# A change to a kernel

A Trainium2 kernel in raw Bass. Each change is traced through the code before it is run; then its result is given, and at the end why.

## The inputs

From the reference program:

~~~python
D_MODEL = 1024
BATCH = 1
SEQ = 256
DEPTH = 2
HEAD_DIM = 64
MOBA_HEADS = 8
MOBA_BLOCK = 256
MOBA_TOPK = 3
SB_HEADS = 8
MLA_HEADS = 8
MLA_Q_LORA = 256
MLA_KV_LORA = 128
MLA_NOPE = 64
MLA_ROPE = 32
MLA_V = 64
MLA_QK = MLA_NOPE + MLA_ROPE
ROPE_THETA = 500000.0
PARTIAL_ROT = HEAD_DIM // 4
Q_BLOCK = 128
D_FF = 2816
N_BRANCH = 3
BRANCH_W = 512
N_SUB = 3
EPS = 1e-6
MOBA_W = MOBA_HEADS * HEAD_DIM
SB_W = SB_HEADS * HEAD_DIM
SPLIT_1 = 3 * MOBA_W
SPLIT_2 = SPLIT_1 + 3 * SB_W
SPLIT_3 = SPLIT_2 + MLA_Q_LORA
SPLIT_4 = SPLIT_3 + MLA_KV_LORA
SPLIT_5 = SPLIT_4 + MLA_ROPE
N_IN = SPLIT_5 + N_BRANCH * D_MODEL
ROPE_THETA_2 = 10000.0
NORM_EPS = 1e-6
BIG = 1e9
NSA_HEADS = 8
NSA_KV_GROUPS = 2
NSA_HEADS_PER_GROUP = NSA_HEADS // NSA_KV_GROUPS
CMP_BLOCK = 32
CMP_STRIDE = 16
CMP_HIDDEN = 256
SLC_BLOCK = 64
SLC_TOPK = 16
WINDOW = 512
NSA_WIDTH = NSA_HEADS * HEAD_DIM
NSA_KV_WIDTH = NSA_KV_GROUPS * HEAD_DIM
DIFF_HEADS = 4
DIFF_QK_WIDTH = DIFF_HEADS * 2 * HEAD_DIM
def setup_inputs(seed=0):
    out = dict(first_inputs(seed))
    for name, value in second_inputs(seed + 1).items():
        if name != "x":
            out[name + "_2"] = value
    return out
def setup_inputs(seed=0):
    import zlib
    import numpy as np
    out = dict(_drawn_inputs(seed))
    spreads = {}
    factors = {'mla_q_norm': 4.281,
     'cmp_pos_k_2': 25.289,
     'cmp_k_w2_2': 2.675,
     'cmp_pos_v_2': 5.178,
     'diff_lq1_2': 4.712,
     'diff_lk1_2': 8.0,
     'diff_lq2_2': 3.483,
     'diff_lk2_2': 8.0,
     'diff_subln_2': 4.208,
     'sgu_norm_2': 8.0,
     'b_merge_2': 8.0,
     'sgu_b_2': 3.443,
     'ffn_norm_2': 2.92}
    for name, (base, spread) in spreads.items():
        noise = np.random.default_rng([zlib.crc32(name.encode()), seed]).standard_normal(out[name].shape)
        drawn = base * np.exp(spread * noise) if base else spread * noise
        out[name] = __import__('jax').numpy.asarray(drawn.astype(out[name].dtype))
    for name, factor in factors.items():
        out[name] = (out[name] * factor).astype(out[name].dtype)
    return out
~~~

## The kernel

This version passes the check below. Parts that the changes do not touch are left out, as marked.

~~~python
import math
from collections import Counter
from contextlib import ExitStack, contextmanager
import numpy as np
import concourse.bass as bass
from concourse import mybir
F32 = mybir.dt.float32
F32R = mybir.dt.float32r
I32 = mybir.dt.int32
ALU = mybir.AluOpType
ACT = mybir.ActivationFunctionType
AX = mybir.AxisListType
P = 128
S = 256
D = 1024
KD = D // P
DEPTH = 2
FF = 2816
HD = 64
HEADS = 8
NJ = FF // 256
TW = 2048
RING = 3
EPS = 1e-6
NEG = -1e30
MLA_NOPE, MLA_ROPE = 64, 32
MLA_QK = MLA_NOPE + MLA_ROPE
C_CMP, N_CMP = 32, (S - 32) // 16 + 1
G = 2
FFN_TILES = 3 * NJ
MIX1_TILES = 39
MIX2_TILES = 42
B1_TILES = 2 * FFN_TILES + MIX1_TILES
B2_TILES = MIX2_TILES + FFN_TILES
N_TILES = DEPTH * (B1_TILES + B2_TILES)
ADA_PER_SUB = 24
ADA_UNITS = DEPTH * 3 * ADA_PER_SUB
CONSTS = {}
_at = 0
for _name, _w in [("ident", 128), ("inv1024", 128), ("negmask", 256), ("cmask", 30), ("cmask01", 30),
                  ("invf", 1), ("rsign", 1), ("eps", 1), ("lam_init", 4)]:
    CONSTS[_name] = (_at, _at + _w)
    _at += _w
N_CONST = _at
N_MATRICES = CONSTS["invf"][0]
BLOCK1 = {}
_at = 0
for _name, _w in [("neg_lower", 128), ("neg_ones", 128),
                  ("inv256", 128), ("inv128", 128), ("negmask_sb", 384)]:
    BLOCK1[_name] = (_at, _at + _w)
    _at += _w
N_BLOCK1 = _at
BLOCK2 = {}
_at = 0
for _name, _w in [("inv128", 128), ("b_merge", 24), ("subln", 1), ("sgu_norm", 4),
                  ("lvec", 256), ("sgu_b", 512), ("sgu_wT", 512), ("w2k", 256), ("w2v", 128), ("pos", 32)]:
    BLOCK2[_name] = (_at, _at + _w)
    _at += _w
N_BLOCK2 = _at
PAR1 = {}
_at = 0
for _name, _w in [("ada_b", 72), ("norm_pre", 24), ("norm_post", 24), ("b_gate", 24), ("q_norm", 2), ("kv_norm", 1)]:
    PAR1[_name] = (_at, _at + _w)
# ... lines 64 to 70 stand in the diff
    37, "g_chunks": 22, "gates": 12, "gt_ready": 2, "gu_free": 22, "gb_ready": 22, "ga_ready": 22, "ub_ready": 22, "ua_ready": 22, "h_ready": 27, "hh_ready": 3, "hi_ready":
    105, "kr_ready": 1, "l_ready": 8, "lo_ready": 105, "m_free": 6, "merges": 6, "mh_ready": 2, "ml_ready": 2,
    "o_ready": 24, "p_ready": 16, "pairs": 12, "part_ready": 8, "pj_out": 37, "pt_ready": 16, "r_ready": 8,
    "raw_full0": 35, "raw_full1": 35, "raw_full2": 35, "rope_done": 9, "rot_in0": 1, "rot_in1": 1, "rot_in2": 1, "rot_in3": 1,
    "rot_kr": 1, "rot_mla0": 1, "rot_mla1": 1, "rot_mla2": 1, "rot_mla3": 1, "rstd_ready": 1,
    "s_ready": 16, "sil_ready": 22, "sm_ready": 16, "sp_ready": 8, "sq_ready": 2, "stat_ready": 1,
    "bank_done": 8, "t2_ready": 27, "t_ready": 16, "tile_used": 105, "w_ready": 8, "x_ready": 9, "y_ready":
    12, "yhi_ready": 12, "z_ready": 8, "zm_ready": 8,
    "bsq_ready": 12,
    "ga_rms": 3,
    "gb_rms": 3,
    "x_rms": 6,
    "xsq_ready": 3,
    "u_ready": 9,
    "u1_ready": 3,
    "tr_ready": 12,
    "gcol_ready": 3,
    "grow_out": 3,
    "mods_ready": 3}
LAYER2 = {
    "a_ready": 11, "aux_out": 5, "aux_ready": 5, "cl_ready": 1, "cp_ready": 1, "cs_ready": 1, "ct_out": 1,
    "ct_ready": 2, "cx_ready": 1, "e_ready": 24, "fills": 32, "g_chunks": 11, "gates": 12, "gh_pre": 1,
    "gh_ready": 1, "gl_ready": 1, "gu_free": 11, "gb_ready": 11, "ga_ready": 11, "ub_ready": 11, "ua_ready": 11, "h_ready": 16, "hi_ready": 75, "hx_ready": 2,
    "lam_exp": 1, "lam_pre": 1, "lo_ready": 75, "m_free": 6, "merges": 6, "mh_ready": 2, "mix_done": 1,
    "ml_ready": 2, "o_ready": 20, "odt_ready": 4, "oh_ready": 4, "ol_ready": 1, "p_ready": 20, "pairs": 8,
    "part_ready": 2, "pj_out": 32, "pt_ready": 20, "raw_full0": 25, "raw_full1": 25, "raw_full2": 25,
    "rope_done": 8, "rot_in0": 2, "rot_in1": 2, "rot_in2": 2, "rot_in3": 2, "rstd_ready": 2, "s_ready": 24, "sg_ready": 1, "sil_ready": 11,
    "sm_ready": 24, "sq_ready": 2, "stat_ready": 2, "bank_done": 5, "t2_ready": 16, "t_ready": 20,
    "tile_used": 75, "ug_ready": 1, "vq_ready": 1, "vr_ready": 1, "vs_ready": 1, "vsum_ready": 1, "wt_ready":
    1, "x_ready": 6, "xb32_ready": 2, "xb_ready": 2, "y_ready": 8, "yhi_ready": 4,
    "xsq_ready": 2,
    "x_rms": 4,
    "u_ready": 6,
    "u1_ready": 2,
    "tr_ready": 8,
    "mods_ready": 1}
FFN_BODY = {"a_ready": 2, "g_chunks": 2, "gu_free": 2, "gb_ready": 2, "ga_ready": 2, "ub_ready": 2, "ua_ready": 2, "hi_ready": 6, "lo_ready": 6, "raw_full0": 2, "raw_full1": 2,
            "raw_full2": 2, "sil_ready": 2, "tile_used": 6}
ADA_BESIDE_1 = {"ada_used": 6, "ada_full0": 3, "ada_full1": 3}
ADA_BESIDE_2 = {"ada_used": 4, "ada_full0": 2, "ada_full1": 2}
class Tally:
    def __init__(self, eng, sems):
        self.eng, self.sems, self.n, self.loops = eng, sems, Counter(), []
    def value(self, name, n):
        v = n * UNIT.get(name, 1)
        for turn, per in self.loops:
            if per.get(name):
                v = turn * (per[name] * UNIT.get(name, 1)) + v
        return v
    def counts(self, name):
        self.n[name] += 1
        return self.sems[name], UNIT.get(name, 1)
    def next(self, name, k=1):
        self.n[name] += k
        return self.sems[name], self.value(name, self.n[name])
    def nth(self, name, n):
        assert n >= 1, (name, n)
        return self.sems[name], self.value(name, n)
    @contextmanager
    def loop(self, count, per):
        before = Counter(self.n)
        with self.eng.Fori(0, count) as turn:
            self.loops.append((turn, per))
            yield turn
            self.loops.pop()
        for name in set(self.n) | set(per):
            made = self.n[name] - before[name]
            assert made in (0, per.get(name, 0)), (name, made)
            if made or not self.loops:
                self.n[name] = before[name] + per.get(name, 0) * count
def build(nc, w, ada, xin, cin, posin, const_in, block1_in, par1_in, block2_in, norms2_in, final_in, out):
    ctx = ExitStack()
    with ctx:
        def sb(name, shape, dt=F32):
            return ctx.enter_context(nc.sbuf_tensor(name, [P] + list(shape), dt))
        raw = sb("raw", [RING, TW])
        whi = sb("whi", [RING, TW], F32R)
        wlo = sb("wlo", [RING, TW], F32R)
        x = sb("x", [2, D])
        hx = sb("hx", [2, KD, S], F32R)
# ... lines 151 to 158 left out
        merged = sb("merged", [KD, S])
        set_a = sb("set_a", [20, S])
# ... lines 161 to 164 left out
        rstd = sb("rstd", [2, S])
# ... lines 166 to 181 left out
        nmax = sb("nmax", [2, 2])
        esum = sb("esum", [2, 2])
        rsum = sb("rsum", [2, 2])
        gts = sb("gts", [2, 24])
        kcT = sb("kcT", [30])
        vcm = sb("vcm", [2, HD])
        cml = sb("cml", [3, 16])
        lam = sb("lam", [8])
        gate_b = sb("gate_b", [24])
        idle = sb("idle", [384], F32R)
        spare = sb("spare", [1])
        ps = ctx.enter_context(nc.psum_tensor("ps", [P, 8, 512], F32))
        def c(name, rows=P):
            a, b = CONSTS[name]
            return const[0:rows, a:b]
        def c1(name):
            a, b = BLOCK1[name]
            return blk[:, a:b]
        def c2(name):
            a, b = BLOCK2[name]
            return blk[:, a:b]
        def p1(name, i=0, n=None):
            a, b = PAR1[name]
            return par1[:, a + i:a + i + n] if n else par1[:, a:b]
        sq = set_a[:, 0:8, :]
        res = set_a[:, 0:8, :].rearrange("p (t c) s -> p t (c s)", t=2)
        unit_x = set_a[:, 8:16, :].rearrange("p (t c) s -> p t (c s)", t=2)
        g_row = set_b[:, 4:8, :].rearrange("p c s -> p (c s)")
        h32 = merged
        HI_BY_SCALAR = 5
        H_BANK = (6, 7, 0, 1)
        ACROSS = ((0, 0), (1, 0), (0, 1), (1, 1))
        ALONG = ((0, 0), (0, 1), (1, 0), (1, 1))
        final_row = adat[:, 0, :]
        ident = c("ident")
        stat = ps[:, 6, :].rearrange("p (c s) -> p c s", c=2)
        names = ["raw_full0", "raw_full1", "raw_full2", "hi_ready", "lo_ready", "tile_used",
                 "ada_full0", "ada_full1", "ada_used", "c_ready", "block1_over", "gt_ready", "first_used",
                 "x_ready", "sq_ready", "bank_done", "bsq_ready", "ga_rms", "gb_rms", "xsq_ready", "x_rms", "u_ready", "u1_ready", "tr_ready",
                 "gcol_ready", "grow_out", "mods_ready", "stat_ready", "t2_ready", "hh_ready", "h_ready",
                 "sil_ready", "gu_free", "a_ready", "gb_ready", "ga_ready", "ub_ready", "ua_ready",
                 "pj_out", "rope_done", "rot_in0", "rot_in1", "rot_in2", "rot_in3", "rot_kr",
                 "rot_mla0", "rot_mla1", "rot_mla2", "rot_mla3",
                 "s_ready", "sm_ready", "e_ready", "p_ready", "t_ready", "pt_ready", "o_ready",
                 "yhi_ready", "y_ready",
                 "z_ready", "zm_ready", "l_ready", "sp_ready", "r_ready", "arg_ready", "w_ready",
                 "kr_ready", "m_free", "mh_ready", "ml_ready",
                 "aux_ready", "aux_out", "xb_ready", "cl_ready", "cs_ready", "cx_ready", "cp_ready",
                 "ct_ready", "ct_out", "rstd_ready", "vsum_ready", "ug_ready", "vr_ready", "oh_ready", "ol_ready",
                 "vs_ready", "sg_ready", "gh_pre", "gh_ready", "gl_ready", "lam_pre", "lam_exp",
                 "ang_ready", "tab_ready", "mix_done", "part_ready",
                 "xb32_ready", "hx_ready", "vq_ready", "odt_ready", "wt_ready"]
        sems = {n: ctx.enter_context(nc.semaphore(n)) for n in names}
        s_load = ctx.enter_context(nc.semaphore("s_load"))
        s_x = ctx.enter_context(nc.semaphore("s_x"))
        s_first = [ctx.enter_context(nc.semaphore(f"s_first{i}")) for i in range(16)]
        s_c = ctx.enter_context(nc.semaphore("s_c"))
        s_idle = ctx.enter_context(nc.semaphore("s_idle"))
        s_const = ctx.enter_context(nc.semaphore("s_const"))
        s_pos = ctx.enter_context(nc.semaphore("s_pos"))
        s_blk1 = ctx.enter_context(nc.semaphore("s_blk1"))
        s_blk2 = ctx.enter_context(nc.semaphore("s_blk2"))
        s_fnorm = ctx.enter_context(nc.semaphore("s_fnorm"))
        s_final = ctx.enter_context(nc.semaphore("s_final"))
        s_out = ctx.enter_context(nc.semaphore("s_out"))
        block = ctx.enter_context(nc.Block())
        def q_moba(h, lo, hi):
            return set_a[64 * (h % 2):64 * (h % 2) + 64, h // 2, lo:hi]
        def k_moba(h, lo, hi):
            return set_a[64 * (h % 2):64 * (h % 2) + 64, 4 + h // 2, lo:hi]
        va = set_a[:, 8:12, :].rearrange("p (t c) s -> p t (c s)", t=2)
        vb = set_b[:, 8:12, :].rearrange("p (t c) s -> p t (c s)", t=2)
        vm = set_a[:, 16:20, :].rearrange("p (t c) s -> p t (c s)", t=2)
        def q_sb(h, lo, hi):
            return set_b[64 * (h % 2):64 * (h % 2) + 64, h // 2, lo:hi]
        def k_sb(h, lo, hi):
            return set_b[64 * (h % 2):64 * (h % 2) + 64, 4 + h // 2, lo:hi]
        def q_mla(h, lo, hi):
            return set_a[0:MLA_QK, h, lo:hi]
        def k_mla(h, lo, hi):
            return set_a[0:MLA_QK, 8 + h, lo:hi]
        rot_k = [merged[:, 2 * i:2 * i + 2, :] for i in range(4)]
        rot_kr = merged[64:96, 6, :]
        rot_mla = [set_a[64:96, 8 + 2 * i:10 + 2 * i, :] for i in range(4)]
        rot_sb = [set_a[:, 16:18, :], set_a[:, 18:20, :], rstd[:, :, :], set_a[:, 16:18, :]]
        pos_in = bufC[:, 0, 0:S].bitcast(I32)
        cq_raw = set_a[:, 12:15, :]
        kr = merged[64:96, 7, :]
        gs = ff[:, :, :]
        a32 = ff[:, 2:4, :]
        last_gates = set_b[:, 0:4, :]
        gate_sum = set_b[:, 0:2, :]
        up_sum = set_b[:, 2:4, :]
        x2 = set_a[:, 16:20, :].rearrange("p (i g) s -> p i g s", i=2)
        v_slc = set_a[:, 12:14, :]
        v_win = set_a[:, 14:16, :]
        def nsa_head(u):
            return 2 * (u // 4) + u % 2
        def nsa_branch(u):
            return u % 4 // 2
        def q_nsa(u, lo, hi):
            h = nsa_head(u)
            return set_a[64 * (h % 2):64 * (h % 2) + 64, 4 + h // 2, lo:hi]
        def k_nsa(u, lo, hi):
            h = nsa_head(u)
            return set_a[64 * (h % 2):64 * (h % 2) + 64, 8 + 2 * nsa_branch(u) + h // 4, lo:hi]
        pcT = merged[0:N_CMP, :, :].rearrange("p a (b t) -> p (a b) t", b=2)
        od = set_a[:, 8:12, :]
        odt = set_a[:, 12:16, :]
        sq_od = set_a[:, 16:20, :]
        u_act = set_a[:, 0:4, :]
        vg = set_a[:, 4:8, :].rearrange("p (t c) s -> p t (c s)", t=2)
        hid = [bufC[0:32, i, 0:256] for i in range(2)]
        gT = bufC[0:32, 1, 0:256]
        xb32 = [t[:, :, :].rearrange("p a b -> p (a b)")[:, 0:480] for t in (bufA, bufB)]
        xhi = [smallhi[:, :], yhi[:, 1, :, :].rearrange("p a s -> p (a s)")]
        xlo = [smalllo[:, :], ylo[:, 1, :, :].rearrange("p a s -> p (a s)")]
        hidT = [bufA[:, 1, 128 + 64 * i:192 + 64 * i].rearrange("p (a b) -> p a b", a=2)[:, :, 0:30] for i in range(2)]
        early = adat[:, :, :].rearrange("p a (c s) -> p (a c) s", s=S)
        late = cact[:, :].rearrange("p (c s) -> p c s", s=S)
        def gates_at(n, half):
            return early[:, 4 * half:4 * half + 4, :] if n == 1 else late if (n, half) == (2, 1) else gs
        cmpl = bufB[:, 0, 0:240]
        first_ada = [raw[:, 1 + i // 2, (i % 2) * D:(i % 2 + 1) * D] for i in range(4)]
        first_ada += [t.rearrange("p a s -> p (a s)") for t in
                      (set_b[:, 0:4, :], set_b[:, 4:8, :], set_b[:, 8:12, :], set_a[:, 16:20, :],
                       merged[:, 0:4, :], merged[:, 4:8, :], ff[:, :, :])]
        first_ada += [adat[:, 0, :], adat[:, 1, :]]
        first_ada += [first_ada[2], first_ada[3], first_ada[4]]
        class Instance:
            def __init__(self, q, k, units, scale, turns, values, pair_units, rows, double_turn, fused=False,
                         halves=True):
                self.q, self.k, self.units, self.scale = q, k, units, scale
                self.turns, self.values, self.pair_units = turns, values, pair_units
                self.rows, self.double_turn, self.fused = rows, double_turn, fused
                self.halves = halves
        def head_values(v, h, kb):
            return v[:, kb, HD * h:HD * h + HD]
        moba = Instance(q_moba, k_moba, 8, HD ** -0.5, 8, lambda u, kb: head_values(va, u, kb), 2,
                        lambda u: (64 * (u % 2), 64 * (u % 2) + 64), True)
        mla = Instance(q_mla, k_mla, 8, MLA_QK ** -0.5, 8, lambda u, kb: head_values(vm, u, kb), 2,
                       lambda u: (64 * (u % 2), 64 * (u % 2) + 64), False, halves=False)
        stick = Instance(q_sb, k_sb, 8, 1.0, 0, lambda u, kb: head_values(vb, u, kb), 2,
                         lambda u: (64 * (u % 2), 64 * (u % 2) + 64), False)
        nsa = Instance(q_nsa, k_nsa, 16, HD ** -0.5, 16,
                       lambda u, kb: (v_slc, v_win)[nsa_branch(u)][:, kb, 128 + HD * (u // 8):128 + HD * (u // 8) + HD], 4,
                       lambda u: (64 * (u % 2), 64 * (u % 2) + 64), True)
        diff = Instance(q_sb, k_sb, 8, HD ** -0.5, 4, lambda u, kb: vb[:, kb, 128 * u:128 * u + 128], 1,
                        lambda u: (0, 128), False, fused=True)
        @block.sync
        def _(sp):
            sp.dma_start(cact[:, :], cin.partition_broadcast(P)).then_inc(s_c, 16)
            for i in (0, 3):
                sp.dma_start(first_ada[i], ada[i]).then_inc(s_first[i], 16)
            sp.dma_start(raw[:, 0, :], w[0]).then_inc(sems["raw_full0"], 16)
            for i in (6, 9, 12):
                sp.dma_start(first_ada[i], ada[i]).then_inc(s_first[i], 16)
            for i in (13, 14, 15):
                sp.wait_ge(sems["first_used"], i - 10)
                sp.dma_start(first_ada[i], ada[i]).then_inc(s_first[i], 16)
            for j, used in ((1, 2), (2, 15)):
                sp.wait_ge(sems["first_used"], used)
                sp.dma_start(raw[:, j, :], w[j]).then_inc(sems[f"raw_full{j}"], 16)
            T = Tally(sp, sems)
            def load(at, j):
                sp.dma_start(raw[:, j, :], w[bass.ds(at, 1), :, :].rearrange("a p n -> p (a n)"))\
                    .then_inc(sems[f"raw_full{j}"], 16)
            def load_ffn(first):
                with sp.Fori(0, NJ) as turn:
                    for j in range(RING):
                        sp.wait_ge(sems["lo_ready"], first + turn * RING + j + 1)
                        load(first + turn * RING + (RING + j), j)
            def load_mixer(first, tiles, beside):
                for k in range(tiles):
                    sp.wait_ge(sems["lo_ready"], first + k + 1)
                    load(first + (k + RING), k % RING)
                    beside(k)
            def exchange(dst, src, heads, half, ready):
                for head in heads:
                    for a, b in ((head, head + half), (head + half, head)):
                        sp.dma_start(dst[a:a + half], src[b:b + half]).then_inc(sems[ready], 16)
            def taken(n):
                sp.wait_ge(*T.nth("pj_out", T.n["pj_out"] + n))
            def beside_block1(k):
                if 1 <= k <= 4:
                    i = k - 1
                    taken(1 + i)
                    exchange(rot_k[i], set_a[:, 2 * i:2 * i + 2, :], (0, HD), HD // 8, f"rot_in{i}")
                elif k == 15:
                    taken(15)
                    exchange(rot_kr, kr, (0,), MLA_ROPE // 2, "rot_kr")
                elif k in (17, 18):
# ... lines 374 to 379 stand in the diff
                    taken(1 + i)
                    exchange(set_a[:, 4 + 2 * i:6 + 2 * i, :], set_a[:, 2 * i:2 * i + 2, :], (0, HD), HD // 2, f"rot_in{i}")
                elif k in (4, 5):
                    i = k - 4
                    taken(4 + 2 * i)
                    exchange(rot_k[i], set_a[:, 8 + 2 * i:10 + 2 * i, :], (0, HD), HD // 2, f"rot_in{2 + i}")
                elif k in (9, 12, 13, 14):
                    i = (9, 12, 13, 14).index(k)
                    taken((9, 12, 13, 14)[i])
                    sp.wait_ge(*T.nth("rope_done", T.n["rope_done"] + (4, 4, 4, 5)[i]))
                    exchange(rot_sb[i], set_b[:, 2 * i:2 * i + 2, :], (0, HD), HD // 2, f"rot_in{i}")
            with T.loop(DEPTH, LAYER1) as layer:
                load_ffn(layer * B1_TILES)
                load_mixer(layer * B1_TILES + FFN_TILES, MIX1_TILES, beside_block1)
                load_ffn(layer * B1_TILES + (FFN_TILES + MIX1_TILES))
            with T.loop(DEPTH - 1, LAYER2) as layer:
                load_mixer(layer * B2_TILES + DEPTH * B1_TILES, MIX2_TILES, beside_block2)
                load_ffn(layer * B2_TILES + (DEPTH * B1_TILES + MIX2_TILES))
            at = DEPTH * B1_TILES + (DEPTH - 1) * B2_TILES
            load_mixer(at, MIX2_TILES, beside_block2)
            with sp.Fori(0, NJ - 1) as turn:
                for j in range(RING):
                    sp.wait_ge(sems["lo_ready"], turn * RING + (at + MIX2_TILES + j + 1))
                    load(turn * RING + (at + MIX2_TILES + RING + j), j)
            for i in range(4):
                t, at = i // 2, slice(i % 2 * 512, i % 2 * 512 + 512)
                sp.wait_ge(s_final, i + 1)
                sp.dma_start(out[:, t, at], res[:, t, at]).then_inc(s_out, 16)
            sp.wait_ge(s_out, 64)
        @block.tensor
        def _(pe):
            T = Tally(pe, sems)
            mm = nc.tensor.matmul
            free6 = [None]
            fresh_h = [False]
            def blocks(out_ap, pairs, start=True, stop=True, skip=False):
                last = None
                for i, (sh, sl, mh, ml) in enumerate(pairs):
                    first, end = i == 0, i == len(pairs) - 1
                    mm(out_ap, sh, mh, start=start and first, stop=False, skip_group_check=skip)
                    mm(out_ap, sh, ml, start=False, stop=False, skip_group_check=skip)
                    last = mm(out_ap, sl, mh, start=False, stop=stop and end, skip_group_check=skip)
                return last
            def tile():
                slot = T.n["lo_ready"] % RING
                pe.wait_ge(*T.next("lo_ready"))
                return slot
            def wait_bank6():
                if free6[0]:
                    pe.wait_ge(*T.nth(*free6[0]))
            def open_fill():
                k = T.n["fills"]
                T.n["fills"] += 1
                if k >= 2:
                    pe.wait_ge(*T.nth("pj_out", k - 1))
                return 4 + k % 2
            def features(bank, slot, width=256, chunks=2):
                if fresh_h[0]:
                    for k in range(KD):
                        pe.wait_ge(*T.next("h_ready"))
                        for i in range(chunks):
                            col = k * width + i * P
                            last = blocks(ps[:, bank, i * S:(i + 1) * S],
                                          [(whi[:, slot, col:col + P], wlo[:, slot, col:col + P],
                                            hhi[:, k, :], hlo[:, k, :])],
                                          start=(k == 0 and i == 0), stop=(k == KD - 1), skip=True)
                    fresh_h[0] = False
                    return last
                for i in range(chunks):
                    last = chunk(bank, slot, i, width)
                return last
            def chunk(bank, slot, i, width=256):
                return blocks(ps[:, bank, i * S:(i + 1) * S],
                              [(whi[:, slot, k * width + i * P:k * width + (i + 1) * P],
                                wlo[:, slot, k * width + i * P:k * width + (i + 1) * P],
                                hhi[:, k, :], hlo[:, k, :]) for k in range(KD)])
            def features_around(between):
                slot = tile()
                bank = open_fill()
                chunk(bank, slot, 0)
# ... lines 460 to 486 left out
            def gate_row(i):
                pe.wait_ge(*T.next("gcol_ready"))
                for m in range(KD):
                    last = nc.tensor.transpose(ps[:, 4 + m // 4, m % 4 * P:(m % 4 + 1) * P],
                                               modf[:, i, 16 + m:17 + m].broadcast_to([P, P]), ident)
# ... lines 492 to 494 left out
            def wait_ropes(n):
                pe.wait_ge(*T.next("rope_done", n))
# ... lines 497 to 552 left out
            def attend(ins, beside, before=lambda u: None, first_turn=lambda: None):
                for s in range(ins.units - 2):
                    if s < ins.units:
                        if not ins.halves:
                            scores(ins, (s,))
                        elif s % 2 == 0:
# ... lines 559 to 572 left out
            def sticks(beside):
                for s in range(HEADS + 3):
                    if s < HEADS and s % 2 == 0:
# ... lines 576 to 587 left out
                    if 1 <= s < HEADS:
# ... lines 589 to 602 left out
            def merge_branch(n, bank=6, between=lambda: None):
# ... lines 604 to 608 left out
                elif k >= 1:
# ... lines 610 to 697 left out
            with T.loop(DEPTH, LAYER1):
# ... lines 699 to 722 left out
                def beside_sticks(s):
# ... lines 724 to 738 left out
                    elif s in (1, 3, 6, 7):
                        merge_gate()
                    elif s == 2:
# ... lines 742 to 753 left out
                    elif s == 4:
# ... lines 755 to 771 left out
                    elif s == 5:
                        merge_branch(0)
                    elif s == 8:
# ... lines 775 to 778 left out
                pe.wait_ge(*T.next("kr_ready"))
# ... lines 780 to 803 left out
            with T.loop(DEPTH, LAYER2) as layer:
# ... lines 805 to 859 left out
                for h in range(HEADS):
# ... lines 861 to 870 left out
                for h in range(HEADS):
# ... lines 872 to 879 left out
                def beside_nsa(s):
                    if s in (1, 3):
                        project("tokens")
                    elif s in (5, 7):
                        project("features")
                    elif s in (9, 11, 13):
# ... lines 886 to 905 left out
                def beside_diff(s):
# ... lines 907 to 910 left out
                    elif s in (3, 4):
                        merge_gate()
                    elif s == 5:
# ... lines 914 to 951 left out
        def _(act):
            T = Tally(act, sems)
# ... lines 954 to 986 left out
            def root(n=1, bank=6):
                act.wait_ge(*T.next("stat_ready"))
                A(rstd[:, 0:n, :], ps[:, bank, 0:n * S].rearrange("p (c s) -> p c s", c=n), ACT.Ln, bias=c("eps"))
                act.drain()
                A(rstd[:, 0:n, :], rstd[:, 0:n, :], ACT.Exp, scale=-0.5).then_inc(*T.counts("rstd_ready"))
# ... lines 992 to 1084 left out
            def sticks(n, beside, earlier=0):
                r0, o0 = T.n["r_ready"], T.n["o_ready"] + earlier
                for s in range(HEADS + 3):
                    if s < HEADS:
                        split_ahead()
                    if 2 <= s <= HEADS + 1:
# ... lines 1091 to 1095 left out
                    if s >= HEADS:
# ... lines 1097 to 1100 left out
                    if s < HEADS:
# ... lines 1102 to 1114 left out
                T.n["r_ready"] += HEADS
# ... lines 1116 to 1210 left out
            with T.loop(DEPTH, LAYER1) as layer:
                sublayer_begin(modf[:, 0, 8:16], modf[:, 0, 0:8])
                with act.If(layer < 1):
                    act.wait_ge(sems["raw_full1"], 16)
                    A(whi[:, 1, :], raw[:, 1, :], ACT.Copy).then_inc(sems["hi_ready"], 1)
# ... lines 1216 to 1243 left out
                def beside_sticks(s):
                    if s == 0:
# ... lines 1246 to 1248 left out
                        A(kr, ps[64:96, 4 + T.n["pj_out"] % 2, 0:S], ACT.Copy).then_inc(*T.counts("pj_out"))
# ... lines 1250 to 1253 left out
                    elif s in (1, 3, 5, 6, 7, 8):
                        merge_step({1: 0, 3: 1, 5: 2, 6: 0, 7: 1, 8: 2}[s], 0, s // 6, True)
                    elif s == 2:
# ... lines 1257 to 1262 left out
                    elif s == 4:
# ... lines 1264 to 1294 left out
            with T.loop(DEPTH, LAYER2) as layer:
# ... lines 1296 to 1353 left out
                def beside_nsa(s):
# ... lines 1355 to 1357 left out
                    elif s in (5, 7):
                        tile_done()
                        take(u_act[:, s - 5:s - 3, :])
                    elif s in (9, 11, 13):
# ... lines 1362 to 1372 left out
                def beside_diff(s):
# ... lines 1374 to 1378 left out
                    elif s in (3, 4):
                        gate_into(gs, 0, 0, s - 3, 0)
                    elif s == 5:
# ... lines 1382 to 1434 left out
        def _(v):
            T = Tally(v, sems)
            tt, ts, stt = nc.vector.tensor_tensor, nc.vector.tensor_scalar, nc.vector.scalar_tensor_tensor
            def over(ap, n, axis=1):
                shape = list(ap.shape)
                shape.insert(axis, n)
                return ap.unsqueeze(axis).broadcast_to(shape)
# ... lines 1442 to 1539 left out
            def rope(plain, turned, dst, cos, sin, ready):
                v.wait_ge(*T.next(ready))
                tt(turned, turned, sin, ALU.mult)
                tt(plain, plain, cos, ALU.mult)
                v.drain()
                tt(dst, plain, turned, ALU.add).then_inc(*T.counts("rope_done"))
                v.drain()
# ... lines 1547 to 1556 left out
            def norms(ins, u, factor):
# ... lines 1558 to 1564 left out
                elif ins.fused and u % 2:
# ... lines 1566 to 1599 left out
            def sticks(n, beside):
                w0 = T.n["w_ready"]
                for s in range(HEADS + 3):
                    if 2 <= s <= HEADS + 1:
# ... lines 1604 to 1607 left out
                    if s < HEADS:
# ... lines 1609 to 1614 left out
                    if 1 <= s <= HEADS:
# ... lines 1616 to 1622 left out
                T.n["w_ready"] += HEADS
                T.n["o_ready"] += HEADS
# ... lines 1625 to 1764 left out
            for i in range(16):
                v.wait_ge(s_first[i], 16)
                nc.vector.tensor_tensor_reduce(first_ada[i], first_ada[i], cact[:, :], 1.0, 0.0, ALU.mult, ALU.add,
                                               modc[:, 0, i:i + 1]).then_inc(*T.counts("first_used"))
                if i == 3:
                    v.wait_ge(s_x, 16)
                    for j in range(3):
                        v.nop().then_inc(*T.counts("x_ready"))
                    square_last()
                elif i == 9:
                    split_low()
                elif i == 11:
                    unit_rows()
            v.wait_ge(s_load, 16 * N_LOADS)
            cos1, sin1 = tables[:, 0, :], tables[:, 1, :]
            cosm, sinm = tables[64:96, 2, :], tables[64:96, 3, :]
            with T.loop(DEPTH, LAYER1) as layer:
                nc.vector.tensor_copy(par1[:, :], par1_all[:, bass.ds(layer * N_PAR1, N_PAR1)])
                shift_scale(0)
                new_gain()
                ts(gate_b[:, 0:24], p1("b_gate"), 0.5, None, ALU.mult)
                sublayer_begin()
                ffn(ada_units=3, after=lambda: (gate_of(0, 0.5), new_gate(), shift_scale(1), new_gain()))
                sublayer_begin()
                v.wait_ge(s_const, 16)
                v.wait_ge(s_blk1, 32)
                def rope_moba(i):
                    x_ = set_a[:, 2 * i:2 * i + 2, :]
                    rope(x_, rot_k[i], x_, over(cos1, 2), over(sin1, 2), f"rot_in{i}")
                for i in range(4):
                    tile_done(False)
                    if i:
                        rope_moba(i - 1)
                tile_done(False)
                rope_moba(3)
                tile_done(False)
                T.n["pj_out"] += 6
                def beside_moba(s):
                    tile_done(False)
                    T.n["pj_out"] += 1
                    last_modulation(s)
                e0, _ = attend(moba, 0, beside_moba)
                norms(moba, 5, None)
                masks(moba, 6, e0)
                masks(moba, 7, e0)
                pair_low(0, 1)
                norms(moba, 6, None)
                tile_done(False)
                norms(moba, 7, None)
                last_modulation(6)
                tile_done(False)
                last_modulation(7)
                T.n["pj_out"] += 2
                pair_low(0, 2)
                def rope_q(i):
                    q_ = set_a[64:96, 2 * i:2 * i + 2, :]
                    rope(q_, rot_mla[i], q_, over(cosm, 2), over(sinm, 2), f"rot_mla{i}")
                def beside_sticks(s):
                    if s == 0:
                        tile_done(False)
                        T.n["pj_out"] += 1
                        T.n["sq_ready"] += 2
                        pair_low(0, 3)
                        root()
                        for i in range(3):
                            g = p1("q_norm", i, 1) if i < 2 else p1("kv_norm")
                            stt(out=set_a[:, 4 + i, :], in0=cq_raw[:, i, :], scalar=g, in1=rstd[:, i // 2, :],
                                op0=ALU.mult, op1=ALU.mult).then_inc(*T.counts("t2_ready"))
                        v.drain()
                        for i in range(3):
                            v.wait_ge(*T.next("hh_ready"))
                            tt(smalllo[:, i * S:(i + 1) * S], set_a[:, 4 + i, :],
                               smallhi[:, i * S:(i + 1) * S].bitcast(F32), ALU.subtract)\
                                .then_inc(*T.counts("h_ready"))
                    elif s == 8:
                        if T.n["lo_ready"] < T.n["tile_used"] + RING:
                            split_low()
                    elif s in (1, 3, 5, 6, 7, 9):
                        merge_step({1: 0, 3: 1, 5: 2, 6: 0, 7: 1, 9: 2}[s], 0, s // 6, True)
                    elif s == 2:
                        tile_done(False)
                        T.n["pj_out"] += 4
                    elif s == 4:
# ... lines 1848 to 1859 stand in the diff
                def beside_mla(s):
                    merge_step(s % 3, 1, s // 3)
                    if s < 5:
                        last_modulation(16 + s)
                e0, _ = attend(mla, 2, beside_mla)
                norms(mla, 5, None)
                masks(mla, 6, e0)
                masks(mla, 7, e0)
                pair_low(2, 1)
                norms(mla, 6, None)
                last_modulation(21)
                merge_step(0, 2, 0)
                norms(mla, 7, None)
                pair_low(2, 2)
                merge_step(1, 2, 0)
                pair_low(2, 3)
                last_merge(lambda half: last_modulation(22 + half))
                output_projection(False, lambda: (gate_of(1, 1.0), new_gate(), shift_scale(2), new_gain()))
                sublayer_begin()
                ffn(ada_units=2, ada_if=layer < DEPTH - 1, after=lambda: (gate_of(2, 0.5), new_gate()))
            v.nop().then_inc(*T.counts("block1_over"))
            v.wait_ge(*T.next("tab_ready"))
            cos2, sin2 = tables2[:, 0, :], tables2[:, 1, :]
            with T.loop(DEPTH, LAYER2) as layer:
                nc.vector.tensor_copy(norms2[:, :], norms2_all[:, bass.ds(layer * 16, 16)])
                nc.vector.tensor_copy(lam[:, 6:8], c("lam_init")[:, bass.ds(layer * 2, 2)])
                v.drain()
                new_gain()
                sublayer_begin()
                v.wait_ge(s_blk2, layer * 16 + 16)
                ts(gate_b[:, 0:24], c2("b_merge"), 0.5, None, ALU.mult)
                def rope_copy(i):
                    v.wait_ge(*T.next(f"rot_in{i}"))
                    turned, scaled = set_a[:, 4 + 2 * i:6 + 2 * i, :], rstd[:, :, :]
                    tt(scaled, set_a[:, 2 * i:2 * i + 2, :], over(cos2, 2), ALU.mult)
                    tt(turned, turned, over(sin2, 2), ALU.mult)
                    v.drain()
                    tt(turned, turned, scaled, ALU.add).then_inc(*T.counts("rope_done"))
                    v.drain()
                def rope_diff(i):
                    x_ = set_b[:, 2 * i:2 * i + 2, :]
                    rope(x_, rot_sb[i], x_, over(cos2, 2), over(sin2, 2), f"rot_in{i}")
                lv = c2("lvec")
                for i in range(2):
                    last = nc.vector.tensor_tensor_reduce(lv[:, 128 * i:128 * i + 64], lv[:, 128 * i:128 * i + 64],
                                                          lv[:, 128 * i + 64:128 * i + 128], 1.0, 0.0,
                                                          ALU.mult, ALU.add, lam[:, i:i + 1])
                last.then_inc(*T.counts("lam_pre"))
                for i in range(2):
                    tile_done(False)
                tile_done()
                T.n["pj_out"] += 3
                v.wait_ge(*T.nth("pj_out", T.n["pj_out"]))
                for kind in range(2):
                    pos = c2("pos")[:, 16 * kind:16 * kind + 16]
                    for g in range(G):
                        for half in range(2):
                            src = x2[:, kind, g, 16 * half:16 * half + 240].rearrange("p (n c) -> p c n", c=16)
                            dst = xb32[kind].rearrange("p (c g n) -> p c g n", g=G, n=N_CMP)[:, 8 * half:8 * half + 8, g, :]
                            last = tt(dst, src[:, 0:16:2, :], over(pos[:, 8 * half:8 * half + 8], N_CMP, 2), ALU.add)
                    last.then_inc(*T.counts("xb32_ready"))
                v.wait_ge(*T.next("lam_exp"))
                stt(out=lam[:, 4:5], in0=lam[:, 3:4], scalar=lam[:, 2:3], in1=lam[:, 6:7],
                    op0=ALU.subtract, op1=ALU.subtract)
                tt(lam[:, 5:6], c2("subln"), lam[:, 7:8], ALU.mult)
                for i in range(2):
                    tile_done(False)
                    rope_copy(i)
                    v.wait_ge(*T.next("hx_ready"))
                    tt(xlo[i][:, 0:480], xb32[i], xhi[i][:, 0:480].bitcast(F32), ALU.subtract)\
                        .then_inc(*T.counts("xb_ready"))
                for i in range(8):
                    tile_done(False)
                    if i < 2:
                        k_ = set_a[:, 8 + 2 * i:10 + 2 * i, :]
                        rope(k_, rot_k[i], k_, over(cos2, 2), over(sin2, 2), f"rot_in{2 + i}")
                    elif i == 4:
                        rope_diff(0)
                rope_diff(1)
                T.n["pj_out"] += 10
                v.wait_ge(*T.next("cl_ready"))
                l30 = cmpl.rearrange("p (h a) -> p h a", h=HEADS)
                l15 = cmpl.rearrange("p (a n) -> p a n", n=N_CMP)
                for i in range(2):
                    stt(out=l30[:, i:HEADS:2, :], in0=ps[:, 6 + i, 0:120].rearrange("p (h a) -> p h a", h=HEADS // 2),
                        scalar=HD ** -0.5, in1=over(c("cmask"), HEADS // 2), op0=ALU.mult, op1=ALU.add)
# ... lines 1946 to 1948 left out
                tt(l15, l15, over(cml[:, 0, :], N_CMP, 2), ALU.subtract).then_inc(*T.counts("cs_ready"))
# ... lines 1950 to 1960 left out
                tt(l15, l15, over(cml[:, 2, :], N_CMP, 2), ALU.mult)
                v.drain()
                tt(l30, l30, over(c("cmask01"), HEADS), ALU.mult).then_inc(*T.counts("cp_ready"))
# ... lines 1964 to 1983 left out
                def beside_diff(s):
# ... lines 1985 to 1987 left out
                    elif s == 1:
# ... lines 1989 to 2010 left out
                for i in range(2):
                    root()
                    for j in range(2):
                        tt(odt[:, 2 * i + j, :], od[:, 2 * i + j, :], rstd[:, j, :], ALU.mult)\
# ... lines 2015 to 2022 left out
                for g in range(4):
                    stt(out=set_b[:, g, :].rearrange("p (n t) -> p n t", n=2),
                        in0=sg[:, g, :].rearrange("p (n t) -> p n t", n=2), scalar=c2("sgu_norm")[:, g:g + 1],
                        in1=over(c2("sgu_b")[:, g * P:(g + 1) * P], 2), op0=ALU.mult, op1=ALU.add)
# ... lines 2027 to 2054 left out
        def _(g):
# ... lines 2056 to 2059 left out
            g.wait_ge(sems["first_used"], 16)
            for i in range(2):
                g.dma_start(adat[:, i, :], ada[16 + i]).then_inc(sems[f"ada_full{i}"], 16)
# ... lines 2063 to 2065 left out
            with g.Fori(0, (ADA_UNITS - 16) // 2 - 1) as turn:
                for i in range(2):
                    g.wait_ge(sems["ada_used"], turn * 2 + i + 1)
                    g.dma_start(adat[:, i, :], ada[bass.ds(turn * 2 + (18 + i), 1), :, :]
                                .rearrange("a p n -> p (a n)")).then_inc(sems[f"ada_full{i}"], 16)
            g.wait_ge(sems["block1_over"], 1)
            for l in range(DEPTH):
                if l:
                    g.wait_ge(sems["mix_done"], l)
# ... lines 2075 to 2077 left out
                g.affine_select(out=wt, in_=wt, compare_op=ALU.is_ge, fill=0.0, base=0, pattern=[[0, 4], [1, P]],
                                channel_multiplier=-1).then_inc(sems["wt_ready"], 1)
            g.wait_ge(sems["mix_done"], DEPTH)
# ... lines 2081 to 2137 left out
def weight_tiles(inp):
# ... lines 2139 to 2161 left out
    for l in range(DEPTH):
# ... lines 2163 to 2171 left out
        put(slab(inp["mla_w_uq"][l], 0, HEADS * MLA_QK))
        put(slab(w, gates + 256))
        put(slab(inp["mla_w_ukv"][l], 0, HEADS * P))
# ... lines 2175 to 2263 left out
~~~

## The check

Each version is built for the chip and then run in the instruction-level simulator with its race detector on. The run must end, and the outputs must be finite and agree with the reference within bounds. A version can fail by a data race, a semaphore race, a deadlock, NaN or inf, wrong values, a read of memory that it has not written, or a refusal by the build. The simulator fills memory that was never written with NaN and refuses most reads of bytes that still belong to an earlier tile.

## Change 1, to the kernel above

~~~diff
--- before.py
+++ after.py
@@ -64,7 +64,7 @@
     _at += _w
 N_PAR1 = _at
 N_LOADS = 2
-UNIT = {"rot_in0": 64, "rot_in1": 64, "rot_in2": 64, "rot_in3": 64, "rot_kr": 32, "rot_mla0": 32, "rot_mla1": 32,
+UNIT = {"kr_ready": 16, "rot_in0": 64, "rot_in1": 64, "rot_in2": 64, "rot_in3": 64, "rot_kr": 32, "rot_mla0": 32, "rot_mla1": 32,
         "rot_mla2": 32, "rot_mla3": 32, "raw_full0": 16, "raw_full1": 16, "raw_full2": 16, "ada_full0": 16, "ada_full1": 16}
 LAYER1 = {
     "a_ready": 22, "ada_full0": 36, "ada_full1": 36, "ada_used": 72, "arg_ready": 8, "e_ready": 16, "fills":
@@ -374,6 +374,10 @@
                     for i in (0, 1) if k == 17 else (2, 3):
                         taken(17 + i)
                         exchange(rot_mla[i], set_a[64:96, 2 * i:2 * i + 2, :], (0,), MLA_ROPE // 2, f"rot_mla{i}")
+                elif k == 23:
+                    sp.wait_ge(*T.nth("rope_done", T.n["rope_done"] + 9))
+                    sp.dma_start(set_a[64:96, 8:16, :], kr.unsqueeze(1).broadcast_to([32, HEADS, S]))\
+                        .then_inc(sems["kr_ready"], 16)
             def beside_block2(k):
                 if k in (1, 2):
                     i = k - 1
@@ -1848,12 +1852,10 @@
                         T.n["pj_out"] += 6
                         tile_done(False)
                         rope_q(0)
-                    if s in (5, 6, 7):
+                    if s == 3:
+                        rope(kr, rot_kr, kr, cosm, sinm, "rot_kr")
+                    elif s in (5, 6, 7):
                         rope_q(s - 4)
-                    if s == 7:
-                        rope(kr, rot_kr, kr, cosm, sinm, "rot_kr")
-                        nc.vector.tensor_copy(set_a[64:96, 8:16, :], over(kr, HEADS))\
-                            .then_inc(*T.counts("kr_ready"))
                     if s < 8:
                         last_modulation(8 + s)
                 sticks(1, beside_sticks)
~~~

### Trace

1. Hunks in order.
 - `UNIT` gains `"kr_ready": 16`; `LAYER1` keeps `"kr_ready": 1`.
 - The sync queue gains, at k == 23 of `beside_block1`, a wait on `rope_done` + 9 and a DMA from `kr` (`merged[64:96, 7, :]`, step 0 over 8) to `set_a[64:96, 8:16, :]`, incrementing `kr_ready` by 16.
 - On the vector queue, `rope(kr, ...)` moves from s == 7 to s == 3, and the `tensor_copy` into `set_a[64:96, 8:16, :]` with its increment goes away.

2. Semaphore values. TensorE waits `T.next("kr_ready")`: 16 in layer 0, turn * 16 + 16 = 32 in layer 1. One DMA per layer gives 16 and 32. The Trainium skill's DMA page says only the full 16 means that all data landed, and the wait asks for the full 16. Vector's tally makes 0 and the loop assertion allows 0. Consistent.

3. Does `rope_done` + 9 cover the scratch under the destination? Vector increments: four in `rope_moba`, then kr at s=3 (5), `rope_q(0)` at s=4 (6), `rope_q(1..3)` at s=5,6,7 (7, 8, 9). `rot_mla[i]` is `set_a[64:96, 8+2i:10+2i]`, precisely the destination. The ninth increment sits on the final `tt(dst, plain, turned, ALU.add)`, so all scratch reads are over. Layer 1 waits for 18, in step with 9 per turn. Sync never advances its own count inside the loop, so the base is right.

4. Is kr rotated before the DMA reads it? It is the fifth increment, and `rope` waits for `rot_kr`, which sync fills at k == 15 after `taken(15)`. Moving it to s=3 swaps only the order of the fifth increment with the `rope_q` ones. TensorE's `wait_ropes` calls are partly left out; nothing printed asks for a `rope_q` at count 5.

5. Deadlock? At k=23 sync first loads tile 26, then waits for s=7. Going by the printed stages: tiles 0..14 are projections, then 15 at s=1, 16 at s=2, 17 at s=3, 18 at s=4, 19 for `merge_branch` at s=5, 20 and 21 as gates at s=6,7, and 22 at s=8. This sum, 15 + 12 gates + 2 + 6 merge + 4 output = 39, equals `MIX1_TILES`. All tiles needed up to s=7 are at index 23 or below, already loaded; no cycle appears.

6. Shapes: destination [32, 8, 256], source [32, 8 with step 0, 256], both fp32, partitions in dim 0. A source may repeat. The destination names each element once. Scalar's K parts lie in partitions 0:64 of `k_mla`, disjoint from 64:96.

7. Who overwrites the source `kr` after the rotation? It lives in `merged[64:96, 7, :]`. The vector stages run `merge_step({1: 0, 3: 1, 5: 2, 6: 0, 7: 1, 9: 2}[s], 0, s // 6, True)`: step 2 of half 0 at s=5, step 2 of half 1 at s=9. TensorE's gates at s=1,3,6,7 and `merge_branch(0)` at 5 and 8 show that step 2 consumes the projected branch. The body of `merge_step` is left out, but a half is four chunks, as in `gates_at` (`4 * half:4 * half + 4`), and the sum belongs in `merged`: half 0 to slots 0:4, half 1 to slots 4:8. Slot 7 is thus written at s=9.

8. Was this ordered before? Yes: the removed copy read kr on the vector queue at s=7, ahead of s=9, and the kernel with it passes the check. Now the read is by DMA, released no earlier than the ninth `rope_done` at s=7, and also gated by `lo_ready` 24 at k=23, whose tile 23 can be split only once slot 2 is free after tile 20. That puts issue around s=7 or s=8, with completion later; the DMA page gives about 2 µs fixed cost.

9. Does anything make vector's s=9 write wait for the DMA? The only printed wait on `kr_ready` is TensorE's `pe.wait_ge(*T.next("kr_ready"))`, after `beside_sticks`. The s=9 merge needs TensorE's s=8 product, issued before that wait. Vector has no `kr_ready` wait. Later loads by sync prove only that the DMA was issued, not completed. So read of slot 7 and write of slot 7 are unordered.

10. Other places: `rot_kr` in slot 6 is consumed earlier than before, ahead of s=9. The half 0 write at s=5 covers slots 0:4 and misses kr. TensorE's later reads of `k_mla` are held by its full wait.

11. Weighing: counts, destination reuse and progress close. The open fault is the DMA's read of `merged[64:96, 7]` against vector's half 1 merge write, with no semaphore between. Wrong values would only follow on a bad timing; the detector should report a data race first. The residual doubt is the unseen `merge_step` body.

Verdict before the run: it fails with a data race (chance of passing: 12 in 100).

### Result

The version failed with a data race.

~~~text
RaceCondition: Single-core race (core 0)
WRITE(merged) without proper synchronization with prior op READ(merged) that updates kr_ready to 16, but this WRITE only waited on kr_ready >= 0. The prior op is SDMA packets on HWDGE queue of SP (qSPDynamicHW) engines 0,1,2,3,4,5,6,7,8,9,10,11,12,13,14,15 (#95 on engine 0).
Prior Instruction I-373 :  SP DMACopy wait:S[rope_done]>=R[SP_tmp_370] out=[dt.float32@set_a_set+329728:[[5120, 32], [256, 8], [1, 256]]] in=[dt.float32@merged_set+132864:[[2048, 32], [0, 8], [1, 256]]] queue=qSPDynamicHW mode=Copy oob_is_err=True cce_op=AluOpType.bypass single_packet=False ant_dge_precooked=False  update:S[kr_ready]+=16
Current Instruction I-11074 : DVE TensorScalarPtr wait:S[gt_ready]>=R[DVE_tmp_11071] out=[dt.float32@merged_set+1024:[[2048, 128], [1, 1024]]] in=[dt.float32@ff_set:[[1024, 128], [1, 1024]], 1, dt.float32@ps_set+3072:[[4096, 128], [1, 1024]]] op0=AluOpType.add reverse0=False op1=AluOpType.mult reverse1=False apply_transpose=False is_tensor_scalar_addr=False is_scalar_tensor_tensor=True is_tensor_tensor_scan=False negate_second_output=False  update:S[m_free]++1
~~~

## Trying a fix

Step 9 found it: SP's I-373 reads `kr` at `merged` +132864, while DVE's I-11074 writes 1024 elements per partition from +1024, slots 4 to 7, having waited for `kr_ready` only to 0. Vector must take the full 16 before its s == 9 `merge_step`.

~~~diff
--- before.py
+++ after.py
@@ -1845,4 +1845,6 @@
                             split_low()
                     elif s in (1, 3, 5, 6, 7, 9):
+                        if s == 9:
+                            v.wait_ge(*T.next("kr_ready"))
                         merge_step({1: 0, 3: 1, 5: 2, 6: 0, 7: 1, 9: 2}[s], 0, s // 6, True)
                     elif s == 2:
~~~

The vector queue now waits for 16 and then 32 before slot 7 is written, and its one wait per layer matches `LAYER1`. The new risk is a deadlock: the DMA needs `lo_ready` 24, made by Vector itself. By s == 7 it has likely counted 22 used tiles, and the s == 8 `split_low` tops up the splits, so tile 23 should be split before the wait. A hidden second race remains possible. Chance of passing: 84 in 100.

The patched version passed the check.

The pass confirms that Vector's wait on `kr_ready` at s == 9 orders the DMA's read before the merge write, and that no deadlock followed; the patched version was not run on a chip. It cures the fault and keeps the DMA and the early rotation. It gives up the overlap of the rest of Vector's s == 9 stage with the copy. The forecast's 22 used tiles and the timely split of tile 23 rested on left-out lines.

## Why change 1 failed

The deciding rule is the Trainium skill's DMA page's: only the full 16 means that the data has landed, so an issued DMA may still be reading its source. Before the change, the `tensor_copy` read `kr` on the Vector queue ahead of the merge write, and Vector's own waits at s == 9, before that write, covered the copy and protected slot 7.

A chip has no order between the two either. If the write came first, merge data would enter `k_mla`; not run.

The trace in hindsight. The verdict before the run was right. Steps 7 to 9 decided it: slot 7 as the source, the half 1 merge write, and no `kr_ready` wait on Vector. The message settles the doubt of step 11 about what the unseen `merge_step` body writes. The pass with a wait placed before the s == 9 `merge_step` agrees with the stage that step 9 gives.

Recounted: 9 `rope_done` per layer, `kr_ready` at 16 and 32, tile 26 loaded at k == 23, and 15 + 12 + 2 + 6 + 4 = 39.

The tile order in step 5 rests partly on left-out lines. So does "`merge_branch(0)` at 5 and 8" in step 7: only the call at s == 5 is printed.

The `lo_ready` 24 of step 8 and of the try counts from the mixer's first tile. The semaphore's value in layer 0 is 33 + 24 = 57, since `load_mixer` starts at `FFN_TILES` = 33. The tile numbers are counted in the same way.

Step 9 is too strong in "Later loads by sync prove only that the DMA was issued, not completed". Within one ring a later packet's write comes after an earlier packet's read, so the full count of a later load that uses every ring of the copy shows that the copy's read is over. The finding stands: the detector found no such path to the merge write.

To carry over. When a compute engine's copy is replaced by a DMA on another queue, look for the next writer of the DMA's source as well as the readers of its destination: the waits that covered the copy's read need not cover the DMA's, and that writer needs an order after the DMA's read. For a writer on a compute engine, a path from the completion semaphore gives it.
